# A change to a kernel

A Trainium2 kernel in Tile for eight cores. Each change is traced through the code before it is run; then its result is given, and at the end why.

## The inputs

From the reference program:

~~~python
D_MODEL = 1024
BATCH = 1
SEQ = 128
DEPTH = 2
DEC_BATCH = 1
DEC_SEQ = 128
PAST_LEN = 128
GRID_W = 64
N_MIXERS = 2
N_CONV_LAYERS = (DEPTH + 1) // 2
N_ATTN_LAYERS = DEPTH // 2
CONV_WIDTH = 31
CONV_PAD = CONV_WIDTH // 2
N_HEADS = 16
N_KV_HEADS = 4
HEAD_DIM = 64
GQA_GROUP = N_HEADS // N_KV_HEADS
ATTN_WIDTH = N_HEADS * HEAD_DIM
WINDOW = 128
BAND_BLOCK = WINDOW
ROPE_THETA = 10000.0
ROPE_PAIRS = HEAD_DIM // 4
N_EXPERTS = 64
N_EXPERT_GROUPS = 8
TOPK_GROUPS = 4
TOP_K = 8
D_EXPERT = 256
D_SHARED = 256
ROUTED_SCALE = 2.5
MOE_BLOCK = 128
NORM_EPS = 1e-6
N_ADA = 6
kernel_name = 'hybrid_conv_swa_moe_diffusion_step'
~~~

The reference program's inputs, by name, type and shape, before any split over the cores:

~~~text
x_prompt: bfloat16 [1, 128, 1024]
x_sample: bfloat16 [1, 128, 1024]
cache_k: bfloat16 [1, 1, 128, 4, 64]
cache_v: bfloat16 [1, 1, 128, 4, 64]
c: bfloat16 [1, 1024]
c_ctx: bfloat16 [1024]
ada_w: bfloat16 [2, 1024, 6144]
ada_b: bfloat16 [2, 6144]
norm_mix: bfloat16 [2, 1024]
norm_ffn: bfloat16 [2, 1024]
conv_w1: bfloat16 [1, 1024, 2048]
conv_b1: bfloat16 [1, 2048]
conv_dw: bfloat16 [1, 31, 1024]
conv_dw_b: bfloat16 [1, 1024]
conv_norm: bfloat16 [1, 1024]
conv_w2: bfloat16 [1, 1024, 1024]
conv_b2: bfloat16 [1, 1024]
attn_wqkv: bfloat16 [1, 1024, 1536]
attn_q_norm: bfloat16 [1, 64]
attn_k_norm: bfloat16 [1, 64]
attn_sink: bfloat16 [1, 16]
attn_wo: bfloat16 [1, 1024, 1024]
router_w: bfloat16 [2, 1024, 64]
router_bias: bfloat16 [2, 64]
exp_w_gate: bfloat16 [2, 64, 1024, 256]
exp_w_up: bfloat16 [2, 64, 1024, 256]
exp_w_down: bfloat16 [2, 64, 256, 1024]
sh_w_gate: bfloat16 [2, 1024, 256]
sh_w_up: bfloat16 [2, 1024, 256]
sh_w_down: bfloat16 [2, 256, 1024]
~~~

## The kernel

This version passes the check below.

~~~python
import numpy as np
import concourse.bass as bass
from concourse import mybir
from concourse.kernels.custom_comms.mesh import tile_mesh_allgather_device, tile_mesh_alltoall_device
BF = mybir.dt.bfloat16
F32 = mybir.dt.float32
ACT = mybir.ActivationFunctionType
ALU = mybir.AluOpType
AX = mybir.AxisListType
M8 = ("core_a", "core_b", "hbm")
G = [list(range(8))]
EPS = 1e-6
NE = 8
NPE = 21
DEPTH = 5
def input_shard_spec():
    return {
        "ada_w": (None, None, M8),
        "ada_b": (None, M8),
        "conv_dw": (None, None, M8),
        "conv_dw_b": (None, M8),
        "cache_k": (None, None, None, ("core_a", "core_b"), None),
        "cache_v": (None, None, None, ("core_a", "core_b"), None),
        "attn_sink": (None, M8),
        "exp_w_gate": (None, M8, None, None),
        "exp_w_up": (None, M8, None, None),
        "exp_w_down": (None, M8, None, None),
        "sh_w_gate": (None, None, M8),
        "sh_w_up": (None, None, M8),
        "sh_w_down": (None, M8, None),
    }
def _rope_tables():
    inv = 10000.0 ** (-np.arange(16, dtype=np.float32) / np.float32(16))
    t = np.arange(128)
    row, col = (t // 64).astype(np.float32), (t % 64).astype(np.float32)
    out = np.zeros((128, 2, 64), np.float32)
    for i, pos in enumerate((row, col)):
        ang = pos[:, None] * inv[None, :].astype(np.float32)
        c, s = np.cos(ang), np.sin(ang)
        o = 32 * i
        out[:, 0, o:o + 16] = c
        out[:, 0, o + 16:o + 32] = c
        out[:, 1, o:o + 16] = -s
        out[:, 1, o + 16:o + 32] = s
    return out.reshape(128, 128)
def _slot_tables():
    t = np.zeros((128, 192), np.float32)
    t[:, 0:64] = np.arange(64)
    t[:, 64:] = np.arange(128)[:, None] < np.arange(128)[None, :]
    return t
class Loader:
    def __init__(self, tc, depth):
        self.tc, self.depth, self.sent = tc, depth, []
    def __call__(self, out, in_):
        d = self.tc.nc.sync.dma_start(out=out, in_=in_)
        if len(self.sent) >= self.depth:
            self.tc.add_manual_dep(
                d.ins, self.sent[-self.depth].ins.name,
                mybir.DependencyInfo(mybir.DependencyClass.Sync, mybir.DependencyReason.DATA),
                reason="load depth")
        self.sent.append(d)
        return d
def kernel(tc, ins, outs):
    nc = tc.nc
    E = mybir.EngineType
    with (
        tc.sbuf_pool(name="const", bufs=1) as cp,
        tc.sbuf_pool(name="wk", bufs=1) as wk,
        tc.sbuf_pool(name="b2p", bufs=10) as b2p,
        tc.sbuf_pool(name="f4p", bufs=5) as f4p,
        tc.sbuf_pool(name="ew", bufs=8) as ewp,
        tc.sbuf_pool(name="hp", bufs=2) as hp,
        tc.psum_pool(name="accp", bufs=1) as accp,
        tc.psum_pool(name="bank", bufs=6) as bankp,
        tc.manual_schedule(engines={E.PE, E.DVE, E.Activation}),
    ):
        pid = nc.sync.partition_id()
        pidv = nc.vector.partition_id()
        pidp = nc.gpsimd.partition_id()
        load = Loader(tc, DEPTH)
        V, A_, P_, T = nc.vector, nc.scalar, nc.gpsimd, nc.tensor
        def bank(shape=(128, 512), dt=F32):
            return bankp.tile(list(shape), dt, name="bk")
        def f4():
            return f4p.tile([128, 8, 129], F32, name="f4")
        def b2():
            return b2p.tile([128, 8, 128], BF, name="b2")
        turns = [0, 0, 0]
        def turn(s):
            turns[s] ^= 1
            return f"x{s}{turns[s]}"
        def gather(s, out, in_):
            tile_mesh_allgather_device(tc, out, in_, "R p f -> S p R f", replica_groups=G, stream=turn(s))
        def kp(a):
            return a.rearrange("(k p) f -> p k f", p=128)
        def ew():
            return ewp.tile([128, 3, 2048], BF, name="ew")
        early = ew()[:].rearrange("p a b -> p (a b)")
        xt = early[:, 0:2048].rearrange("p (s f) -> p s f", s=2)
        dg = early[:, 2048:2048 + 31 * 128].rearrange("p (j f) -> p j f", j=31)
        r8 = lambda a: a.rearrange("(r c) -> r c", c=128)
        va = wk.tile([32, 128], BF, name="va")
        vb_ = wk.tile([96, 128], BF, name="vbb")
        V.memset(va[:], 0.0)
        V.memset(vb_[:], 0.0)
        aw = [ew()[:].rearrange("p a b -> p (a b)").rearrange("p (k f) -> p k f", k=8) for l in range(2)]
        awv = [kp(ins["ada_w"][l]) for l in range(2)]
        sy = nc.sync
        for q in range(4):
            sy.dma_start(out=aw[0][:, 2 * q:2 * q + 2], in_=awv[0][:, 2 * q:2 * q + 2])
            if q == 0:
                A_.dma_start(out=va[0:8], in_=r8(ins["c_ctx"][:]))
                A_.dma_start(out=va[8:16], in_=r8(ins["c"][0]))
                A_.dma_start(out=va[16:28], in_=ins["ada_b"].rearrange("l (r c) -> (l r) c", c=128))
        sy.dma_start(out=xt[:, 0], in_=ins["x_prompt"][0])
        sy.dma_start(out=xt[:, 1], in_=ins["x_sample"][0])
        P_.dma_start(out=vb_[43:59], in_=ins["norm_mix"].rearrange("l (r c) -> (l r) c", c=128))
        b1 = ins["conv_b1"][0].rearrange("(h r c) -> h r c", h=2, c=128)
        w1 = wk.tile([128, 8, 2, 128], BF, name="w1")
        w1v = ins["conv_w1"][0].rearrange("(k p) (h c) -> p k h c", p=128, h=2)
        for h in range(2):
            load(w1[:, :, 1 - h], w1v[:, :, 1 - h, bass.ds(pid * 128, 128)])
        P_.dma_start(out=vb_[0:31], in_=ins["conv_dw"][0])
        P_.dma_start(out=vb_[59:75], in_=ins["norm_ffn"].rearrange("l (r c) -> (l r) c", c=128))
        P_.dma_start(out=vb_[32:40], in_=r8(ins["conv_norm"][0]))
        sy.dma_start(out=vb_[31:32], in_=ins["conv_dw_b"][:, :])
        sy.dma_start(out=vb_[40:41], in_=r8(ins["conv_b2"][0])[bass.ds(pid, 1)])
        sy.dma_start(out=vb_[41:42], in_=b1[0, bass.ds(pid, 1)])
        sy.dma_start(out=vb_[42:43], in_=b1[1, bass.ds(pid, 1)])
        w2 = wk.tile([128, 8, 128], BF, name="w2")
        load(w2[:], kp(ins["conv_w2"][0])[:, :, bass.ds(pid * 128, 128)])
        for q in range(4):
            load(aw[1][:, 2 * q:2 * q + 2], awv[1][:, 2 * q:2 * q + 2])
        rw = [wk.tile([128, 8, 64], BF, name=f"rw{l}") for l in range(2)]
        shg = [wk.tile([128, 8, 64], BF, name=f"shg{l}") for l in range(2)]
        shd = [wk.tile([64, 1024], BF, name=f"shd{l}") for l in range(2)]
        def load_small(l):
            load(rw[l][:], kp(ins["router_w"][l]))
            load(shg[l][:, :, 0:32], kp(ins["sh_w_gate"][l]))
            load(shg[l][:, :, 32:64], kp(ins["sh_w_up"][l]))
            load(shd[l][32:64], ins["sh_w_down"][l])
        load_small(0)
        load_small(1)
        rb = wk.tile([128, 2, 64], BF, name="rb")
        load(rb[:], ins["router_bias"][:, :].partition_broadcast(128))
        wq = wk.tile([128, 8, 256], BF, name="wq")
        wqv = kp(ins["attn_wqkv"][0])
        load(wq[:, :, 0:128], wqv[:, :, bass.ds(pid * 128, 128)])
        kvh = pid // 2
        load(wq[:, :, 128:192], wqv[:, :, bass.ds(kvh * 64 + 1024, 64)])
        load(wq[:, :, 192:256], wqv[:, :, bass.ds(kvh * 64 + 1280, 64)])
        def load_experts(l):
            res = []
            for e in range(NE):
                w = ew()
                gu = w[:, 0:2].rearrange("p a b -> p (a b)").rearrange("p (k f) -> p k f", k=8)
                for q in range(4):
                    for i, nm in enumerate(("exp_w_gate", "exp_w_up")):
                        load(gu[:, 2 * q:2 * q + 2, 256 * i:256 * i + 256], kp(ins[nm][l, e])[:, 2 * q:2 * q + 2])
                d = w[:, 2].rearrange("p (k f) -> p k f", k=2)
                v = kp(ins["exp_w_down"][l, e])
                for q in range(2):
                    for h in range(2):
                        load(d[:, q, 512 * h:512 * h + 512], v[:, q, 512 * h:512 * h + 512])
                res.append(w)
            return res
        wo = wk.tile([128, 8, 128], BF, name="wo")
        load(wo[:], kp(ins["attn_wo"][0])[:, :, bass.ds(pid * 128, 128)])
        kc = wk.tile([128, 2, 64], BF, name="kc")
        vc = wk.tile([128, 64], BF, name="vc")
        for i in range(2):
            load(kc[:, i], ins["cache_k"][0, 0, :, 0])
        load(vc[:], ins["cache_v"][0, 0, :, 0])
        nw = wk.tile([128, 3, 64], BF, name="nw")
        load(nw[:, 0], ins["attn_q_norm"][0].partition_broadcast(128))
        load(nw[:, 1], ins["attn_q_norm"][0].partition_broadcast(128))
        load(nw[:, 2], ins["attn_k_norm"][0].partition_broadcast(128))
        snk = wk.tile([128, 2], BF, name="snk")
        load(snk[:], ins["attn_sink"][0].partition_broadcast(128))
        rope_d = nc.inline_tensor(_rope_tables(), name="rope_tab")
        rope = wk.tile([128, 2, 64], F32, name="rope")
        load(rope[:].rearrange("p a b -> p (a b)"), rope_d[:, :])
        tab_d = nc.inline_tensor(_slot_tables(), name="slot_tab")
        tab = wk.tile([128, 192], F32, name="tab")
        load(tab[:], tab_d[:, :])
        ex0 = load_experts(0)
        ident_f = cp.tile([128, 128], F32, name="ident_f")
        P_.memset(ident_f[:], 0.0)
        P_.affine_select(out=ident_f[:], in_=ident_f[:], compare_op=ALU.not_equal, fill=1.0, base=0,
                         pattern=[[-1, 128]], channel_multiplier=1)
        ident = cp.tile([128, 128], BF, name="ident")
        V.tensor_copy(ident[:], ident_f[:])
        tri = cp.tile([128, 128], BF, name="tri")
        ones = cp.tile([128, 128], BF, name="ones")
        V.memset(ones[:], 1.0)
        one = cp.tile([128, 1], BF, name="one")
        V.memset(one[:], 1.0)
        mhalf = cp.tile([128, 1], F32, name="mhalf")
        V.memset(mhalf[:], -0.5)
        upad = [wk.tile([128, 2, 158], BF, name=f"upad{s}") for s in range(2)]
        uf = [wk.tile([128, 158], F32, name=f"uf{s}") for s in range(2)]
        for s in range(2):
            V.memset(upad[s][:], 0.0)
            V.memset(uf[s][:], 0.0)
        vp = bank((128, 32), BF)
        T.transpose(vp[:], va[:], ident[0:32, 0:32])
        vec = cp.tile([128, 32], F32, name="vec")
        V.tensor_copy(vec[:], vp[:])
        sc32 = cp.tile([128, 16], F32, name="sc32")
        A_.activation(sc32[:], vec[:, 0:16], ACT.Silu)
        sc = cp.tile([128, 2, 16], BF, name="sc")
        V.tensor_copy(sc[:, 0], sc32[:])
        V.tensor_tensor(sc[:, 1], sc32[:], sc[:, 0], ALU.subtract)
        scv = sc[:].rearrange("p x (s k) -> p k x s", s=2)
        vec2 = cp.tile([128, 96], F32, name="vec2")
        def ada_own(l):
            ps = bank((128, 6, 4))
            for k in range(8):
                for j in range(6):
                    T.matmul(ps[:, j].rearrange("p (x s) -> p x s", x=2), aw[l][:, k, 128 * j:128 * j + 128], scv[:, k],
                             start=(k == 0 and j == 0), stop=(k == 7), skip_group_check=True)
            own = wk.tile([128, 6, 2], F32, name=f"adao{l}")
            V.tensor_tensor(own[:], ps[:, :, 0:2],
                            vec[:, 16 + 6 * l:22 + 6 * l].unsqueeze(2).to_broadcast([128, 6, 2]), ALU.add)
            V.tensor_tensor(own[:], own[:], ps[:, :, 2:4], ALU.add)
            al = cp.tile([128, 8, 12], F32, name=f"ada{l}")
            gather(2, al[:], own[:].rearrange("p j s -> p (j s)"))
            return al
        def ada_use(l, al):
            av = al[:].rearrange("p r (j s) -> p (r j) s", s=2)
            A = []
            sh = []
            for n, (shift, scale, gcol) in enumerate(((0, 1, 43 + 8 * l), (3, 4, 59 + 8 * l))):
                a = cp.tile([128, 8, 2], F32, name=f"A{l}{n}")
                V.scalar_tensor_tensor(a[:], av[:, 8 * scale:8 * scale + 8], 1.0,
                                       vec2[:, gcol:gcol + 8].unsqueeze(2).to_broadcast([128, 8, 2]), ALU.add, ALU.mult)
                A.append(a)
                st = cp.tile([128, 2, 8, 2], BF, name=f"sh{l}{n}")
                sh.append(st)
            mine = cp.tile([128, 6, 1, 2], F32, name=f"mine{l}")
            def rest():
                for n, shift in enumerate((0, 3)):
                    s_ = av[:, 8 * shift:8 * shift + 8]
                    V.tensor_copy(sh[n][:, 0], s_)
                    V.tensor_tensor(sh[n][:, 1], s_, sh[n][:, 0], ALU.subtract)
                V.tensor_copy(mine[:], av.rearrange("p (i r) s -> p i r s", r=8)[:, :, bass.ds(pidv, 1)])
            return (av, mine[:, :, 0], A, sh), rest
        def rstd_r(s, ssum):
            r = wk.tile([128, 1], F32, name=f"rstd{s}")
            V.tensor_scalar(r[:], ssum, 1.0 / 1024.0, EPS, ALU.mult, ALU.add)
            P_.tensor_tensor(r[:], r[:], mhalf[:], ALU.pow)
            return r
        def gathered_r(s, full):
            ssum = wk.tile([128, 1], F32, name=f"ssum{s}")
            V.tensor_reduce(ssum[:], full[:, :, 128], AX.X, ALU.add)
            return rstd_r(s, ssum[:])
        def r_bcast(s, r):
            ps = bank((128, 128))
            T.matmul(ps[:], r[:].to_broadcast([128, 128]), ident_f[:], start=True, stop=True)
            rs = wk.tile([128, 128], F32, name=f"rs{s}")
            A_.copy(rs[:], ps[:])
            return rs
        def exchange(s, own):
            sq = wk.tile([128, 128], BF, name=f"sqo{s}")
            A_.square(sq[:], own[:, 0:128])
            yield 0.5, 0.1
            ps = bank((128, 1))
            T.matmul(ps[:], sq[:], one[:], start=True, stop=True)
            V.tensor_copy(own[:, 128:129], ps[:])
            full = f4()
            gather(s, full[:], own[:])
            return full
        def scale_split(s, full, A):
            ya, hi, lo = f4(), b2(), b2()
            for q in range(4):
                sl = slice(2 * q, 2 * q + 2)
                V.tensor_tensor(ya[:, sl, 0:128], full[:, sl, 0:128], A[:, sl, s:s + 1].to_broadcast([128, 2, 128]), ALU.mult)
                A_.copy(hi[:, sl], ya[:, sl, 0:128])
                if q < 2:
                    P_.tensor_tensor(lo[:, sl], ya[:, sl, 0:128], hi[:, sl], ALU.subtract)
                yield 0, 0.35
            for q in range(2, 4):
                sl = slice(2 * q, 2 * q + 2)
                V.tensor_tensor(lo[:, sl], ya[:, sl, 0:128], hi[:, sl], ALU.subtract)
            return hi, lo
        def bcast_shift(sh, w, n, name):
            ps = bank((128, 2, n))
            for s in range(2):
                for x in range(2):
                    for d in range(8):
                        T.matmul(ps[:, s], sh[:, x, d, s:s + 1].to_broadcast([128, 128]), w[:, d],
                                 start=(x == 0 and d == 0), stop=(x == 1 and d == 7))
                    if n == 256:
                        yield 0, 0.9
            out = cp.tile([128, 2, n], F32, name=name)
            V.tensor_copy(out[:], ps[:])
            return out
        rwf = [wk.tile([128, 8, 64], F32, name=f"rwf{l}") for l in range(2)]
        rwf1 = rwf[1]
        def rw_f32(l, copy):
            copy(rwf[l][:], rw[l][:])
        def moe_pre(l, s, ada, full, shrw, box):
            av, mine, A, sh = ada
            def t(shape, name):
                return wk.tile(list(shape), F32, name=f"{name}{s}")
            r = gathered_r(s, full)
            ya = f4()
            for q in range(4):
                sl = slice(2 * q, 2 * q + 2)
                V.tensor_tensor(ya[:, sl, 0:128], full[:, sl, 0:128], A[1][:, sl, s:s + 1].to_broadcast([128, 2, 128]), ALU.mult)
            yield 0, 1.4
            rs = r_bcast(s, r)
            yield 0.3, 0.1
            lg = bank((128, 64))
            for d in range(8):
                T.matmul(lg[:], ya[:, d, 0:128], rwf[l][:, d], start=(d == 0), stop=(d == 7))
            th = t((128, 64), "th")
            V.scalar_tensor_tensor(th[:], lg[:], r[:], shrw[:, s], ALU.mult, ALU.add)
            A_.activation(th[:], th[:], ACT.Tanh, scale=0.5)
            yield 0.2, 1.0
            h = b2()
            def hpart(qs):
                for q in qs:
                    sl = slice(2 * q, 2 * q + 2)
                    V.tensor_mul(full[:, sl, 0:128], full[:, sl, 0:128], rs[:].unsqueeze(1).to_broadcast([128, 2, 128]))
                    for d in range(2 * q, 2 * q + 2):
                        A_.activation(h[:, d], full[:, d, 0:128], ACT.Identity, bias=av[:, 24 + d, s:s + 1], scale=A[1][:, d, s:s + 1])
            hpart((0,))
            scr = t((128, 64), "scr")
            V.tensor_scalar(scr[:], th[:], 0.5, 0.5, ALU.mult, ALU.add)
            ch = t((128, 64), "ch")
            V.tensor_tensor(ch[:], scr[:], rb[:, l], ALU.add)
            yield 0, 0.75
            hpart((1,))
            m8 = t((128, 8, 8), "m8")
            chg = ch[:].rearrange("p (g e) -> p g e", e=8)
            for q in range(8):
                V.max(m8[:, q], chg[:, q])
            yield 0, 0.75
            hpart((2,))
            gs = t((128, 8), "gs")
            V.tensor_tensor(gs[:], m8[:, :, 0], m8[:, :, 1], ALU.add)
            yield 0, 0.75
            hpart((3,))
            box["h"] = h
            g8 = t((128, 8), "g8")
            V.max(g8[:], gs[:])
            yield 0, 0.75
            gm = t((128, 8), "gm")
            V.tensor_scalar(gm[:], gs[:], g8[:, 3:4], -1e30, ALU.is_lt, ALU.mult)
            V.tensor_tensor(chg, chg, gm[:].unsqueeze(2).to_broadcast([128, 8, 8]), ALU.add)
            t8 = t((128, 8), "t8")
            W = t((128, 64), "W")
            den = t((128, 1), "den")
            V.max(t8[:], ch[:])
            yield 0.2, 0.5
            msk = t((128, 8), "msk")
            V.tensor_scalar(msk[:], ch[:, bass.ds(pidv * 8, 8)], t8[:, 7:8], None, ALU.is_ge)
            mb = wk.tile([128, 8], BF, name=f"mb{s}")
            V.tensor_copy(mb[:], msk[:])
            yield 0.1, 0.5
            cum = bank((128, 2, 8))
            T.matmul(cum[:, 0], tri[:], mb[:], start=True, stop=True)
            T.matmul(cum[:, 1], ones[:], mb[:], start=True, stop=True)
            rk = t((128, 8), "rk")
            V.tensor_scalar(rk[:], msk[:], -1e4, 1e4, ALU.mult, ALU.add)
            V.scalar_tensor_tensor(W[:], ch[:], t8[:, 7:8], scr[:], ALU.is_ge, ALU.mult, accum_out=den[:])
            V.tensor_tensor(rk[:], cum[:, 0], rk[:], ALU.add)
            box["cum"], box["rk"] = cum, rk
            S = wk.tile([128, 8, 64], BF, name=f"S{s}")
            V.tensor_tensor(S[:], tab[:, 0:64].unsqueeze(1).to_broadcast([128, 8, 64]), rk[:].unsqueeze(2).to_broadcast([128, 8, 64]), ALU.is_equal)
            box["S"] = S
            rd = t((128, 1), "rd")
            V.reciprocal(rd[:], den[:])
            wo_ = t((128, 8), "wown")
            V.tensor_scalar(wo_[:], W[:, bass.ds(pidv * 8, 8)], rd[:], 1.25, ALU.mult, ALU.mult)
            whl = wk.tile([128, 2, 8], BF, name=f"whl{s}")
            V.tensor_copy(whl[:, 0], wo_[:])
            V.tensor_tensor(whl[:, 1], wo_[:], whl[:, 0], ALU.subtract)
            box["whl"] = whl
            yield 0, 0.75
        def slots_of(s, S, whl):
            ST = wk.tile([128, 4, 128], BF, name=f"ST{s}")
            wsl = wk.tile([128, 4], F32, name=f"wsl{s}")
            Sf = S[:].rearrange("p e c -> p (e c)")
            tp = bank((128, 4, 128), BF)
            for p in range(4):
                T.transpose(tp[:, p], Sf[:, 128 * p:128 * p + 128], ident[:])
            A_.copy(ST[:], tp[:])
            ws = bank((128, 64))
            for p in range(4):
                T.matmul(ws[:, 16 * p:16 * p + 16], Sf[:, 128 * p:128 * p + 128], whl[:].rearrange("p x e -> p (x e)"), start=True, stop=True)
            wsc = wk.tile([128, 64], F32, name=f"wsc{s}")
            V.tensor_copy(wsc[:], ws[:])
            for h in range(2):
                V.tensor_tensor(wsl[64 * h:64 * h + 64], wsc[64 * h:64 * h + 64, h:64:18], wsc[64 * h:64 * h + 64, 8 + h:64:18], ALU.add)
            return ST, wsl
        def moe_sparse(l, s, box, experts, accs):
            while side.get("moe"):
                yield 0.2, 0
            side["moe"] = True
            h = box["h"]
            acc = accp.tile([128, 8, 128], F32, name="acc")
            accs.append(acc)
            hT = b2()
            for q in range(2):
                tp = bank((128, 4, 128), BF)
                for d in range(4):
                    T.transpose(tp[:, d], h[:, 4 * q + d], ident[:])
                (A_.copy if q else V.tensor_copy)(hT[:, 4 * q:4 * q + 4], tp[:])
            yield 0, 0.6
            sp = bank((64, 128))
            for d in range(8):
                T.matmul(sp[:], shg[l][:, d], h[:, d], start=(d == 0), stop=(d == 7))
            sh_s = wk.tile([64, 2, 128], F32, name=f"sh_s{s}")
            A_.activation(sh_s[32:64, 0], sp[0:32], ACT.Tanh, scale=0.5)
            A_.mul(sh_s[32:64, 1], sp[0:32], 0.5)
            sh_h = wk.tile([64, 128], BF, name=f"sh_h{s}")
            V.scalar_tensor_tensor(sh_s[32:64, 0], sh_s[32:64, 0], 1.0, sh_s[32:64, 1], ALU.add, ALU.mult)
            V.tensor_tensor(sh_h[32:64], sp[32:64], sh_s[32:64, 0], ALU.mult)
            yield 0, 0.6
            yield from moe_round(l, s, hT, box["S"], box["whl"], acc, experts, sh_h)
        def moe_round(l, s, hT, S, whl, acc, experts, sh_h):
            Sf = S[:].rearrange("p e c -> p (e c)")
            def pick(p):
                xg = b2()
                for q in range(2):
                    ps = bank((128, 4, 128))
                    for d in range(4):
                        T.matmul(ps[:, d], hT[:, 4 * q + d], Sf[:, 128 * p:128 * p + 128], start=True, stop=True)
                    (A_.copy if q else V.tensor_copy)(xg[:, 4 * q:4 * q + 4], ps[:])
                return xg
            def gate_up(p, gu, xg, ds):
                for d in ds:
                    for h in range(2):
                        w = experts[2 * p + h][:, 0:2].rearrange("p a b -> p (a b)").rearrange("p (k f) -> p k f", k=8)
                        T.matmul(gu[64 * h:64 * h + 64], xg[:, d, 64 * h:64 * h + 64], w[:, d], start=(d == 0), stop=(d == 7))
            def act(p, gu):
                sg = hp.tile([128, 256], F32, name="sg")
                A_.activation(sg[:], gu[:, 0:256], ACT.Tanh, scale=0.5)
                V.scalar_tensor_tensor(sg[:], sg[:], 1.0, gu[:, 0:256], ALU.add, ALU.mult)
                hh = hp.tile([128, 2, 128], BF, name="hh")
                V.scalar_tensor_tensor(hh[:].rearrange("p f c -> p (f c)"), gu[:, 256:512], wsl[:, p:p + 1], sg[:], ALU.mult, ALU.mult)
                return hh
            def flip(hh):
                tp = bank((128, 2, 128), BF)
                for f in range(2):
                    T.transpose(tp[:, f], hh[:, f], ident[:])
                hT_ = hp.tile([128, 2, 128], BF, name="hT_")
                A_.copy(hT_[:], tp[:])
                return hT_
            def down(p, hT_):
                y = b2()
                yf = y[:].rearrange("p a b -> p (a b)")
                for dh in range(2):
                    ps = bank((128, 512))
                    for f in range(2):
                        for h in range(2):
                            wd = experts[2 * p + h][:, 2].rearrange("p (k f) -> p k f", k=2)
                            T.matmul(ps[64 * h:64 * h + 64], hT_[:, f, 64 * h:64 * h + 64], wd[:, f, 512 * dh:512 * dh + 512],
                                     start=(f == 0), stop=(f == 1))
                    (A_.copy if dh else V.tensor_copy)(yf[:, 512 * dh:512 * dh + 512], ps[:])
                return y
            def combine(p, y):
                for d in range(8):
                    T.matmul(acc[:, d], y[:, d], ST[:, p], start=False, stop=(p == 3), skip_group_check=True)
            xg = pick(0)
            yield 0, 0.7
            ST, wsl = slots_of(s, S, whl)
            yield 0.2, 0.4
            gu = bank((128, 512))
            gate_up(0, gu, xg, range(4))
            yield 0, 1.0
            for d in range(8):
                T.matmul(acc[:, d], shd[l][32:64, 128 * d:128 * d + 128], sh_h[32:64], start=(d % 4 == 0), stop=False,
                         skip_group_check=True)
            xg1 = pick(1)
            gate_up(0, gu, xg, range(4, 8))
            hh = act(0, gu)
            yield 0, 1.8
            y = None
            for p in range(4):
                if p < 3:
                    gu = bank((128, 512))
                    gate_up(p + 1, gu, xg1, range(4))
                    yield 0, 1.05
                hT_ = flip(hh)
                if p < 3:
                    xg1_ = xg1
                    if p < 2:
                        xg1 = pick(p + 2)
                    gate_up(p + 1, gu, xg1_, range(4, 8))
                    hh = act(p + 1, gu)
                    yield 0, 1.6
                if y is not None:
                    combine(p - 1, y)
                y = down(p, hT_)
                yield 0, 1.6
            combine(3, y)
            yield 0.1, 0.5
        def moe_post(s, acc, mine, own):
            pt = b2()
            V.tensor_copy(pt[:, 0:4], acc[:, 0:4])
            A_.copy(pt[:, 4:8], acc[:, 4:8])
            rx = b2()
            tile_mesh_alltoall_device(tc, rx[:], pt[:], replica_groups=G, stream=turn(s))
            side["moe"] = False
            yield 3.2, 0.4
            rp = bank((128, 128))
            for q in range(8):
                T.matmul(rp[:], ident[:], rx[:, q], start=(q == 0), stop=(q == 7))
            V.scalar_tensor_tensor(own[:, 0:128], rp[:], mine[:, 5, s:s + 1], own[:, 0:128], ALU.mult, ALU.add)
        al0 = ada_own(0)
        own = [cp.tile([128, 129], F32, name=f"own{s}") for s in range(2)]
        y0, rr0 = [], []
        for s in range(2):
            xsq = b2()
            xss = wk.tile([128, 1], F32, name=f"xss{s}")
            A_.activation(xsq[:].rearrange("p a b -> p (a b)"), xt[:, s], ACT.Square, accum_out=xss[:])
            y = f4()
            xp = bank((128, 8, 128), BF)
            for d in range(8):
                T.transpose(xp[:, d], xt[:, s, 128 * d:128 * d + 128], ident[:])
            V.tensor_copy(y[:, 0:4, 0:128], xp[:, 0:4])
            A_.copy(y[:, 4:8, 0:128], xp[:, 4:8])
            rr0.append(rstd_r(s, xss[:]))
            y0.append(y)
        vp2 = bank((128, 96), BF)
        T.transpose(vp2[:], vb_[:], ident[0:96, 0:96])
        V.tensor_copy(vec2[:], vp2[:])
        rs0 = [r_bcast(s, rr0[s]) for s in range(2)]
        for j in range(NPE):
            if j % 3 == 2:
                A_.activation(dg[:, j], ident[:], ACT.Copy, scale=vec2[:, j:j + 1])
            else:
                V.tensor_scalar(dg[:, j], ident[:], vec2[:, j:j + 1], None, ALU.mult)
        ada0, rest0 = ada_use(0, al0)
        av0, mine0, A0, sh0 = ada0
        cb = wk.tile([128, 2, 2], F32, name="cb")
        for s in range(2):
            P_.tensor_copy(own[s][:, 0:128].unsqueeze(1), y0[s][:, bass.ds(pidp, 1), 0:128])
        def mix_residual(s, mine, mp):
            V.scalar_tensor_tensor(own[s][:, 0:128], mp[:], mine[:, 2, s:s + 1], own[s][:, 0:128], ALU.mult, ALU.add)
        gb = [wk.tile([128, 1], F32, name=f"gb{s}") for s in range(2)]
        side = {}
        def conv_layer(s):
            hi, lo = yield from scale_split(s, y0[s], A0[0])
            yield 0.3, 0.7
            up_ = bank((128, 2, 128))
            def part(src_, x, half, ks):
                for k in ks:
                    T.matmul(up_[:, half], w1[:, k, half], src_[:, k], start=(x == 0 and k == 0 and half == 1),
                             stop=(x == 1 and k == 7), skip_group_check=True)
            part(hi, 0, 1, range(8))
            part(hi, 0, 0, range(8))
            part(lo, 1, 1, range(8))
            part(lo, 1, 0, range(8))
            yield 0, 1.7
            if s == 0:
                rest0()
                bp = bank((128, 2, 4))
                for half in range(2):
                    for k in range(8):
                        T.matmul(bp[:, half].rearrange("p (x s) -> p x s", x=2), w1[:, k, half], sh0[0][:, :, k],
                                 start=(k == 0), stop=(k == 7))
                V.tensor_tensor(cb[:], bp[:, :, 0:2], vec2[:, 41:43].unsqueeze(2).to_broadcast([128, 2, 2]), ALU.add)
                V.tensor_tensor(cb[:], cb[:], bp[:, :, 2:4], ALU.add)
                V.tensor_scalar(cb[:], cb[:], 0.5, None, ALU.mult)
            yield 0.3, 0.1
            gt = hp.tile([128, 256], F32, name="sg")[:].rearrange("p (a b) -> p a b", a=2)
            V.tensor_tensor(gt[:, 1], up_[:, 1], rs0[s][:], ALU.mult)
            A_.activation(gt[:, 1], gt[:, 1], ACT.Tanh, bias=cb[:, 1, s:s + 1], scale=0.5)
            V.scalar_tensor_tensor(gt[:, 0], up_[:, 0], 0.5, rs0[s][:], ALU.mult, ALU.mult)
            V.tensor_scalar(gt[:, 0], gt[:, 0], cb[:, 0, s:s + 1], None, ALU.add)
            yield 0.4, 0.5
            u = uf[s][:, 15:143]
            V.scalar_tensor_tensor(u, gt[:, 1], 1.0, gt[:, 0], ALU.add, ALU.mult)
            V.tensor_copy(upad[s][:, 0, 15:143], u)
            V.tensor_tensor(upad[s][:, 1, 15:143], u, upad[s][:, 0, 15:143], ALU.subtract)
            cps = bank((128, 128))
            dwo = wk.tile([128, 129], F32, name=f"dwo{s}")
            dc = wk.tile([128, 128], F32, name=f"dc{s}")
            pe = [(x, j) for x in range(2) for j in range(NPE)]
            dv = list(range(NPE, 31))
            n = 4
            for i in range(n):
                for x, j in pe[len(pe) * i // n:len(pe) * (i + 1) // n]:
                    T.matmul(cps[:], dg[:, j], upad[s][:, x, j:j + 128], start=(x == 0 and j == 0), stop=(x == 1 and j == NPE - 1))
                for j in dv[len(dv) * i // n:len(dv) * (i + 1) // n]:
                    if j == NPE:
                        V.tensor_scalar(dc[:], uf[s][:, j:j + 128], vec2[:, j:j + 1], vec2[:, 31:32], ALU.mult, ALU.add)
                    else:
                        V.scalar_tensor_tensor(dc[:], uf[s][:, j:j + 128], vec2[:, j:j + 1], dc[:], ALU.mult, ALU.add)
                yield 0, 0.9
            V.tensor_tensor(dwo[:, 0:128], cps[:], dc[:], ALU.add)
            yield 0.2, 0.2
            dwa = yield from exchange(s, dwo)
            V.tensor_scalar(gb[s][:], mine0[:, 2, s:s + 1], vec2[:, 40:41], None, ALU.mult)
            V.tensor_scalar(own[s][:, 0:128], own[s][:, 0:128], gb[s][:], None, ALU.add)
            if s == 0:
                rw_f32(0, V.tensor_copy)
                A_.copy(tri[:], tab[:, 64:192])
                side["shrw0"] = yield from bcast_shift(sh0[1], rw[0], 64, "shrw0")
            yield 3.2, 0.4
            r = gathered_r(s, dwa)
            yield 0.9, 0.1
            rs = r_bcast(s, r)
            yield 0.4, 0.1
            sv, hi, lo = f4(), b2(), b2()
            for q in range(4):
                sl = slice(2 * q, 2 * q + 2)
                V.tensor_mul(sv[:, sl, 0:128], dwa[:, sl, 0:128], rs[:].unsqueeze(1).to_broadcast([128, 2, 128]))
                for d in range(2 * q, 2 * q + 2):
                    A_.activation(sv[:, d, 0:128], sv[:, d, 0:128], ACT.Silu, scale=vec2[:, 32 + d:33 + d])
                yield 0, 0.5
                (A_.copy if q % 2 else V.tensor_copy)(hi[:, sl], sv[:, sl, 0:128])
                (P_ if q % 2 == 0 else V).tensor_tensor(lo[:, sl], sv[:, sl, 0:128], hi[:, sl], ALU.subtract)
            yield 0.4, 0.3
            mp = bank((128, 128))
            for x, src_ in enumerate((hi, lo)):
                for k in range(8):
                    T.matmul(mp[:], w2[:, k], src_[:, k], start=(x == 0 and k == 0), stop=(x == 1 and k == 7))
            yield 0.3, 0.9
            mix_residual(s, mine0, mp)
            full = yield from exchange(s, own[s])
            yield 3.6, 0.1
            yield from moe_pre(0, s, ada0, full, side["shrw0"], pre0[s])
        def layer1_params():
            al1 = ada_own(1)
            yield 4.0, 1.4
            ada1, rest1 = ada_use(1, al1)
            rest1()
            yield 0.3, 0.6
            shq = yield from bcast_shift(ada1[3][0], wq, 256, "shq")
            yield 0.5, 0.3
            side["shrw1"] = yield from bcast_shift(ada1[3][1], rw[1], 64, "shrw1")
            yield 0, 1.0
            snkf = wk.tile([128, 2], F32, name="snkf")
            V.tensor_copy(snkf[:], snk[:])
            kcT = wk.tile([128, 128], F32, name="kcT")
            tc_ = bank((128, 128), BF)
            T.transpose(tc_[:], kc[:].rearrange("p a d -> p (a d)"), ident[:])
            V.tensor_copy(kcT[:], tc_[:])
            side["snkf"], side["kcT"], side["shq"], side["ada1"] = snkf, kcT, shq, ada1
            yield 0, 0.3
        def attention(s, full):
            while "ada1" not in side:
                yield 0.3, 0
            mine1, A1, shq, snkf, kcT = side["ada1"][1], side["ada1"][2], side["shq"], side["snkf"], side["kcT"]
            nwf = nw[:].rearrange("p h d -> p (h d)")
            def t(shape, name, dt=F32):
                big = {"pb": [128, 2, 256], "pT": [128, 2, 2, 128], "oo": [128, 256]}.get(name, list(shape))
                ap = wk.tile(big, dt, name=f"at_{name}")
                return ap[tuple(slice(0, d) for d in shape)]
            r = gathered_r(s, full)
            hi, lo = yield from scale_split(s, full, A1[0])
            yield 0.3, 0.7
            qp = bank((128, 256))
            for x, src_ in enumerate((hi, lo)):
                for k in range(8):
                    T.matmul(qp[:], src_[:, k], wq[:, k], start=(x == 0 and k == 0), stop=(x == 1 and k == 7))
            qkv = t((128, 256), "qkv")
            V.scalar_tensor_tensor(qkv[:], qp[:], r[:], shq[:, s], ALU.mult, ALU.add)
            sq = t((128, 192), "asq")
            A_.square(sq[:], qkv[:, 0:192])
            qw = t((128, 192), "qw")
            V.tensor_tensor(qw[:], qkv[:, 0:192], nwf, ALU.mult)
            ss = t((128, 3), "ass")
            V.tensor_reduce(ss[:], sq[:].rearrange("p (h d) -> p h d", h=3), AX.X, ALU.add)
            V.tensor_scalar(ss[:], ss[:], 1.0 / 64.0, EPS, ALU.mult, ALU.add)
            P_.tensor_tensor(ss[:], ss[:], mhalf[:].to_broadcast([128, 3]), ALU.pow)
            vb = t((128, 64), "vb", BF)
            A_.copy(vb[:], qkv[:, 192:256])
            qkb = t((128, 256), "qkb")
            ssb = ss[:].unsqueeze(2).to_broadcast([128, 3, 64])
            h3 = lambda a: a.rearrange("p (h d) -> p h d", h=3)
            if s == 0:
                V.tensor_tensor(h3(qkb[:, 0:192]), h3(qw[:]), ssb, ALU.mult)
            else:
                t1 = t((128, 192), "t1")
                t2 = t((128, 192), "t2")
                V.tensor_tensor(h3(t1[:]), h3(qw[:]), rope[:, 0].unsqueeze(1).to_broadcast([128, 3, 64]), ALU.mult)
                qs = qw[:].rearrange("p (h g two d) -> p h g two d", h=3, two=2, d=16)
                ts = t2[:].rearrange("p (h g two d) -> p h g two d", h=3, two=2, d=16)
                rs_ = rope[:, 1].rearrange("p (g two d) -> p g two d", two=2, d=16)
                for two in range(2):
                    for g_ in range(2):
                        V.tensor_tensor(ts[:, :, g_, two], qs[:, :, g_, 1 - two],
                                        rs_[:, g_, two].unsqueeze(1).to_broadcast([128, 3, 16]), ALU.mult)
                V.tensor_tensor(t1[:], t1[:], t2[:], ALU.add)
                V.tensor_tensor(h3(qkb[:, 0:192]), h3(t1[:]), ssb, ALU.mult)
            A_.copy(qkb[:, 192:256], qkb[:, 128:192])
            yield 2.2 + 0.6 * s, 1.2
            qkT = t((128, 2, 128), "qkT")
            tp = bank((128, 2, 128))
            for i in range(2):
                T.transpose(tp[:, i], qkb[:, 128 * i:128 * i + 128], ident_f[:])
            V.tensor_copy(qkT[:], tp[:])
            yield 0.6, 0.2
            n = 128 * (s + 1)
            pb = t((128, 2, n), "pb", BF)
            mx = t((128, 2), "mx")
            nm = t((128, 2), "nm")
            den = t((128, 2), "aden")
            es = t((128, 2), "es")
            p32 = f4()[:].rearrange("p a b -> p (a b)")[:, 0:2 * n].rearrange("p (a b) -> p a b", a=2)
            sp = [bank((128, n)) for hh in range(2)]
            for hh in range(2):
                rr = slice(64 * hh, 64 * hh + 64)
                T.matmul(sp[hh][:, 0:128], qkT[rr, 0], qkT[rr, 1], start=True, stop=True)
                if s == 1:
                    T.matmul(sp[hh][:, 128:256], qkT[rr, 0], kcT[rr], start=True, stop=True)
            for hh in range(2):
                V.tensor_reduce(mx[:, hh:hh + 1], sp[hh][:], AX.X, ALU.max)
            V.scalar_tensor_tensor(mx[:], mx[:], 0.125, snkf[:], ALU.mult, ALU.max)
            V.tensor_scalar(nm[:], mx[:], -1.0, None, ALU.mult)
            for hh in range(2):
                A_.activation(p32[:, hh], sp[hh][:], ACT.Exp, bias=nm[:, hh:hh + 1], scale=0.125, accum_out=den[:, hh:hh + 1])
            for hh in range(2):
                A_.activation(es[:, hh:hh + 1], snkf[:, hh:hh + 1], ACT.Exp, bias=nm[:, hh:hh + 1])
            V.tensor_tensor(es[:], es[:], den[:], ALU.add)
            V.reciprocal(es[:], es[:])
            V.tensor_tensor(pb[:], p32, es[:].unsqueeze(2).to_broadcast([128, 2, n]), ALU.mult)
            yield 2.8, 0.4
            m = s + 1
            pT_ps = bank((128, 2, m, 128), BF)
            for hh in range(2):
                for i in range(m):
                    T.transpose(pT_ps[:, hh, i], pb[:, hh, 128 * i:128 * i + 128], ident[:])
            pT = t((128, 2, m, 128), "pT", BF)
            V.tensor_copy(pT[:], pT_ps[:])
            yield 0.5, 0.2
            op = bank((128, 128))
            for hh in range(2):
                rr = slice(64 * hh, 64 * hh + 64)
                T.matmul(op[rr], vb[:], pT[:, hh, 0], start=True, stop=(s == 0))
                if s == 1:
                    T.matmul(op[rr], vc[:], pT[:, hh, 1], start=False, stop=True)
            w = 256 if s == 0 else 128
            oo = t((128, w), "oo", BF)
            if s == 0:
                A_.copy(oo[:, 128:192], qkb[:, 128:192])
                A_.copy(oo[:, 192:256], vb[:])
            V.tensor_copy(oo[:, 0:128], op[:])
            oa = t((128, 8, w), "oa", BF) if s == 0 else b2()
            gather(s, oa[:], oo[:])
            yield 3.6, 0.2
            if s == 0:
                side["oa"] = oa
            mp = bank((128, 128))
            for k in range(8):
                T.matmul(mp[:], wo[:, k], oa[:, k, 0:128], start=(k == 0), stop=(k == 7))
            mix_residual(s, mine1, mp)
            return (yield from exchange(s, own[s]))
        def chain(s, acc):
            if s == 0:
                A_.copy(rwf1[:], rw[1][:])
            yield from moe_post(s, acc, mine0, own[s])
            full = yield from exchange(s, own[s])
            yield 3.6, 0.1
            full = yield from attention(s, full)
            yield 3.6, 0.1
            yield from moe_pre(1, s, side["ada1"], full, side["shrw1"], pre1[s])
        def final(s, acc):
            yield from moe_post(s, acc, side["ada1"][1], own[s])
            yield 0.4, 0.4
            tp = bank((128, 128))
            T.transpose(tp[:], own[s][:, 0:128], ident_f[:])
            ob = wk.tile([128, 128], BF, name=f"ob{s}")
            V.tensor_copy(ob[:], tp[:])
            oall = b2()
            gather(s, oall[:], ob[:])
            yield 4.0, 0.2
            nc.sync.dma_start(out=outs[s][0], in_=oall[:].rearrange("p r f -> p (r f)"))
        def run(programs, t):
            live = [[start, g] for start, g in programs]
            while live:
                for one in live:
                    if one[0] <= t:
                        break
                else:
                    t = min(ready for ready, g in live)
                    continue
                try:
                    w, c = next(one[1])
                except StopIteration:
                    live.remove(one)
                    continue
                t += c
                one[0] = t + w
        pre0, pre1 = [{}, {}], [{}, {}]
        acc0, acc1 = [[], []], [[], []]
        experts = {0: ex0}
        def stream(s):
            yield from conv_layer(s)
            yield from moe_sparse(0, s, pre0[s], ex0, acc0[s])
            if s == 1:
                experts[1] = load_experts(1)
            yield from chain(s, acc0[s][0])
            while 1 not in experts:
                yield 0.3, 0
            yield from moe_sparse(1, s, pre1[s], experts[1], acc1[s])
            yield from final(s, acc1[s][0])
        run([(25.0, stream(0)), (25.0, stream(1)), (45.0, layer1_params())], 25.0)
        oa = side["oa"]
        nc.sync.dma_start(out=outs[2][0, 0], in_=oa[:, 0:8:2, 128:192])
        nc.sync.dma_start(out=outs[3][0, 0], in_=oa[:, 0:8:2, 192:256])
~~~

## The check

Each version is built for the chip and then run in the instruction-level simulator with its race detector on. The run must end, and the outputs must be finite and agree with the reference within bounds. A version can fail by a data race, a semaphore race, a deadlock, NaN or inf, wrong values, a read of memory that it has not written, or a refusal by the build. The simulator fills memory that was never written with NaN and refuses most reads of bytes that still belong to an earlier tile. Tile gives a tile its slot at its first write; tiles of one tag take their slots in the order in which the code first writes them, while other ready work may be reordered; a deadlock over slots is found when the kernel is built.

## Change 1, to the kernel above

~~~diff
--- before.py
+++ after.py
@@ -396,9 +396,9 @@
                 V.tensor_tensor(wsl[64 * h:64 * h + 64], wsc[64 * h:64 * h + 64, h:64:18], wsc[64 * h:64 * h + 64, 8 + h:64:18], ALU.add)
             return ST, wsl
         def moe_sparse(l, s, box, experts, accs):
-            while side.get("moe"):
+            prio[s] = 1
+            while side.get("moe", 0) != 2 * l + s:
                 yield 0.2, 0
-            side["moe"] = True
             h = box["h"]
             acc = accp.tile([128, 8, 128], F32, name="acc")
             accs.append(acc)
@@ -500,11 +500,12 @@
             yield 0.1, 0.5
         def moe_post(s, acc, mine, own):
             pt = b2()
+            prio[s] = 0
             V.tensor_copy(pt[:, 0:4], acc[:, 0:4])
             A_.copy(pt[:, 4:8], acc[:, 4:8])
             rx = b2()
             tile_mesh_alltoall_device(tc, rx[:], pt[:], replica_groups=G, stream=turn(s))
-            side["moe"] = False
+            side["moe"] = side.get("moe", 0) + 1
             yield 3.2, 0.4
             rp = bank((128, 128))
             for q in range(8):
@@ -543,6 +544,7 @@
             V.scalar_tensor_tensor(own[s][:, 0:128], mp[:], mine[:, 2, s:s + 1], own[s][:, 0:128], ALU.mult, ALU.add)
         gb = [wk.tile([128, 1], F32, name=f"gb{s}") for s in range(2)]
         side = {}
+        prio = [0, 0, 2]
         def conv_layer(s):
             hi, lo = yield from scale_split(s, y0[s], A0[0])
             yield 0.3, 0.7
@@ -773,16 +775,15 @@
             yield 4.0, 0.2
             nc.sync.dma_start(out=outs[s][0], in_=oall[:].rearrange("p r f -> p (r f)"))
         def run(programs, t):
-            live = [[start, g] for start, g in programs]
+            live = [[start, n, g] for n, (start, g) in enumerate(programs)]
             while live:
-                for one in live:
-                    if one[0] <= t:
-                        break
-                else:
-                    t = min(ready for ready, g in live)
+                ready = [one for one in live if one[0] <= t]
+                if not ready:
+                    t = min(one[0] for one in live)
                     continue
+                one = min(ready, key=lambda one: (prio[one[1]], one[1]))
                 try:
-                    w, c = next(one[1])
+                    w, c = next(one[2])
                 except StopIteration:
                     live.remove(one)
                     continue
~~~

### Trace

1. The diff, hunk by hunk.
 - `moe_sparse`: the boolean `side["moe"]` becomes a ticket. Stream s enters layer l when the counter equals `2 * l + s`, and `prio[s] = 1` is set. It guards the one `acc` PSUM tile.
 - `moe_post`: `prio[s] = 0`, and the counter goes up by one.
 - `prio = [0, 0, 2]` is new; it is a Python list that owns no memory.
 - `run`: the pick becomes the ready program of least `(prio, index)`. This changes the order in which PE, DVE and Activation instructions are written; no shape, index or operand changes.

2. Can the ticket hang the generators? Tickets run 0:(0,0), 1:(0,1), 2:(1,0), 3:(1,1). Stream 0 needs `1 in experts`, set by stream 1 after its layer-0 rounds, when the counter is 1. Stream 1's `moe_post` makes it 2, stream 0's makes it 3. Pollers return `0.2, 0` or `0.3, 0`, so they become unready and others are picked. It closes: the loop ends. `prio` is assigned before any generator runs.

3. Is `aw[1]` read early enough? Eleven `ew` tiles share 8 slots, so the last expert of `ex0` needs `aw[1]` freed by `ada_own(1)`. Order by hand from 25.0: at 45.6 stream 0 is ready only at 45.9 and stream 1 at 46.1; so `layer1_params` runs `ada_own(1)` at 45.6. Stream 0 enters `moe_sparse` at 62.55. It closes.

4. The remaining question is which buffers two streams share. In `attention`, `ap = wk.tile(big, dt, name=f"at_{name}")` has no stream in the name, and `wk` has `bufs=1`. So `at_qkb` and `at_vb` each have one slot. Stream 1 may write them only after stream 0's last readers, namely `A_.copy(oo[:, 128:192], qkb[:, 128:192])`, `A_.copy(oo[:, 192:256], vb[:])` and the matmul on `vb[:]`, all in stream 0's piece after `yield 0.5, 0.2`. PE, DVE and Activation are under `manual_schedule`, so written order is queue order. The question is whether stream 1's `qkv` piece is written before that `oo` piece.

5. New order, layer 0.
 - At 66.65 stream 0 pauses; params runs the third of four `shq` pieces, to 67.55.
 - Stream 1 (ready 71.25) now outranks stream 0, and its `moe_pre` interleaves: 72.9, 73.0; stream 0 74.6; stream 1 75.6; stream 0 77.2; stream 1 80.2, 80.7; stream 0 81.75; stream 1 82.25; stream 0 83.85; stream 1 84.6, then it polls with priority 1.
 - Stream 0 finishes its rounds at 92.55. Params gets its fourth `shq` piece, to 93.45. `moe_post(0)` ends 93.85, counter 1.
 - Stream 1 enters at once: 94.45, 95.05, 95.75, 96.15 (pause 0.2). Params gets the piece that copies `shq` out, to 96.45.
 - Stream 0 does the residual and exchange (97.55, 99.45, ready 103.05), then polls for `ada1`.
 - Stream 1's rounds have no more pauses before 114.3, and params has rank 2, so nothing of it is written until then.

6. New order from 114.3.
 - Params, `shrw1` piece: 115.3.
 - Stream 1, `moe_post`: 115.7, ready 118.9.
 - Params: `side["ada1"]` is set, 116.0.
 - Stream 0 enters `attention`: four pieces to 117.4, then `0.3, 0.7` to 118.1, ready 118.4.
 - Stream 0: `qkv` piece writes `at_qkb` and `at_vb`, 119.6, ready 121.8.
 - Stream 1: residual and square, 119.7, ready 120.2.
 - Stream 1: exchange, 120.3, ready 123.9.
 - Stream 0: `qkT` 122.0, ready 122.6; softmax 123.0, ready 125.8.
 - Stream 1 enters `attention` at 123.9: four pieces to 125.3.
 - At 125.5 only stream 1 is ready. It writes its `qkv` piece, with `A_.copy(vb[:], ...)` and the writes of `qkb`. Stream 0's `pT` piece comes at 126.7 and its `oo` piece later still.

7. Is that an artefact that the old order shares? Old picks, by hand: stream 0's rounds end 83.0; all params pieces are written by 88.8, before stream 1's `moe_pre` starts at 90.2. So `ada1` is set by 88.8, and stream 0 enters `attention` at 93.0. Then stream 0's `qkv` piece ends 97.05 and its `oo` piece is written by 104.65, while stream 1 is still in its layer-0 rounds, so before stream 1's `qkv` piece. The old order clears the slot; the new one does not.

8. What the crossing does. Stream 1's Activation write of `at_vb` needs the slot that stream 0's tile holds until its matmul and its `A_.copy(oo[:, 192:256], vb[:])` are done. That copy stands later in the same Activation order. `tc.manual_schedule` keeps Activation in the written order, so the copy cannot pass the waiting write. `at_qkb`, written by DVE, is held through Activation: the `oo` copy of stream 0's `qkb` stands behind stream 1's `A_.copy(qkb[:, 192:256], qkb[:, 128:192])`, which waits for that write. The wait is circular.

9. Other places: `acc` keeps one holder by the ticket. Exchange streams still use separate `x0`, `x1` and `x2` names. `b2`, `f4` and `bank` slot order also moves, but step 8 already stands.

10. Weighing: the written order is fixed by the printed costs, so the crossing is the same on every build. The forecast is a slot deadlock on the `at_` tiles, found when the kernel is built, before any value could be wrong. What uncertainty remains lies in the hand count of the pick order.

Verdict before the run: it deadlocks (chance of passing: 10 in 100).

### Result

The version deadlocked.

~~~text
concourse.bass_interp.DeadlockException: Deadlock detected!
Tile at_vb_2127 (needed by I-2128, InstTensorCopy from kernel.py::675) is waiting for a slot of tag 'at_vb' (without tag= or offset=, a tile's tag is its name) of pool 'wk' (bufs=1); all of that tag's slots are held by at_vb_2022.
Tile at_qkb_2129 (needed by I-2138, InstTensorTensor from kernel.py::693) is waiting for a slot of tag 'at_qkb' (without tag= or offset=, a tile's tag is its name) of pool 'wk' (bufs=1); all of that tag's slots are held by at_qkb_2024.
If the tiles on a line above must be live at the same time, raise bufs= for their tag or give some of them another tag.
Core 0, ins I-2139, InstTensorCopy from kernel.py::694 deadlocked waiting for instruction I-2138, InstTensorTensor from kernel.py::693 to complete in instruction I-2139
Core 0, ins I-2139, InstTensorCopy from kernel.py::694 deadlocked waiting for instruction I-2128, InstTensorCopy from kernel.py::675 to start in instruction I-2139
Core 0, ins I-2144, InstTensorCopy from kernel.py::744 deadlocked waiting for instruction I-2139, InstTensorCopy from kernel.py::694 to start in instruction I-2144
Core 0, ins I-2145, InstTensorCopy from kernel.py::745 deadlocked waiting for instruction I-2144, InstTensorCopy from kernel.py::744 to start in instruction I-2145
Core 0, ins I-2146, InstTensorCopy from kernel.py::746 deadlocked waiting for instruction I-2138, InstTensorTensor from kernel.py::693 to start in instruction I-2146
Core 0, ins I-2152, InstRemoteDMABroadcastHostgenTriggerAnt from custom_comms/mesh.py::144 deadlocked waiting for instruction I-2145, InstTensorCopy from kernel.py::745 to complete in instruction I-2152
Core 0, ins I-2152, InstRemoteDMABroadcastHostgenTriggerAnt from custom_comms/mesh.py::144 deadlocked waiting for instruction I-2144, InstTensorCopy from kernel.py::744 to complete in instruction I-2152
[cut]
~~~

## Trying a fix

Steps 4 to 8 found it: `at_vb_2127` and `at_qkb_2129` wait for slots held by `at_vb_2022` and `at_qkb_2024`, whose `oo` copies I-2144 and I-2145 stand behind I-2139. The new pick needs a gate ordering whole attentions; it covers every shared `at_` tag without spending SBUF.

~~~diff
--- before.py
+++ after.py
@@ -647,5 +647,5 @@
             yield 0, 0.3
         def attention(s, full):
-            while "ada1" not in side:
+            while "ada1" not in side or (s == 1 and "oa" not in side):
                 yield 0.3, 0
             mine1, A1, shq, snkf, kcT = side["ada1"][1], side["ada1"][2], side["shq"], side["snkf"], side["kcT"]
@@ -747,7 +747,7 @@
             oa = t((128, 8, w), "oa", BF) if s == 0 else b2()
             gather(s, oa[:], oo[:])
-            yield 3.6, 0.2
             if s == 0:
                 side["oa"] = oa
+            yield 3.6, 0.2
             mp = bank((128, 128))
             for k in range(8):
~~~

Stream 1 starts attention only once stream 0's last `at_` accesses that stream 1 can displace are written. Stream 0 needs nothing from stream 1 there, so polling ends. While waiting, stream 1 keeps one `f4` tile; later the two streams need about four of five, and `b2` stays under ten. No space is added. The risk is a hidden slot crossing in the layer 1 order, which looks small. Chance of passing: 88 in 100.

The patched version passed the check.

The patched version passed the check, so both circles are gone there; it was not run on a chip. The gate cures them but adds more order than needed: `gathered_r` and `scale_split` write no `at_` tile, so the shared slots do not require stream 1 to hold them back. "The new pick needs a gate" is too strong: tags per stream would also separate the slots. By the code, a gate just before stream 1's `qkv` piece would give the same order to the `at_` tiles. Moving `side["oa"] = oa` was not tested alone.

## Why change 1 failed

The message names the two tags, their one slot each and the tiles that hold it; a slot is held until its tile's readers and writers finish. Under `tc.manual_schedule(engines={E.PE, E.DVE, E.Activation})` each queue keeps the written order, so no such reader may stand behind the next tile's first write, in its own queue or through an instruction that it waits for. Here I-2145 stands behind I-2128, and I-2144 behind I-2139, which waits for I-2138. Writing stream 0's `oo` piece before stream 1's `qkv` piece avoids both. Before the change no line demanded that order of the two streams; only the old pick in `run` happened to write stream 0's `oo` piece first.

On a chip. The build stops while the instructions are being ordered, so no program exists and nothing reaches a chip.

The trace in hindsight. The forecast was right, and by the right cause. Steps 4 and 8 decided it: one slot for `at_vb` and `at_qkb`, and fixed Activation order. Step 6's order of stream 1's `qkv` piece before stream 0's `oo` piece is confirmed by the instruction numbers; its clock times are a hand count that no run prints. Step 7's old order is likewise a hand count; the passing kernel supports its outcome only. Step 6 is false where it says that only stream 1 is ready at 125.5 and puts stream 0's `pT` piece after stream 1's `qkv` piece. Tiles and instructions share one count, and only four numbers lie between I-2139 and I-2144. The `op` tile, its two matmuls and the `oo` tile fill them, so the `pT` piece was written before stream 1's `qkv` piece. The crossing with the `oo` piece is not affected. Step 9 left the `b2`, `f4` and `bank` order open; the patched version's pass shows no deadlock over them in its own written order.

To carry over. When a change alters the order in which generators write instructions for manually scheduled engines, check each tile tag that two streams share and whose tiles can outnumber its `bufs` slots: no access that must free a slot may wait, through queue order or a dependency, behind the first write that waits for that slot. Writing the old tile's last read before the new tile's first write is the simple way to ensure it for that pair.
